# A change to a kernel

A Trainium2 kernel in raw Bass. Each change is traced through the code before it is run; then its result is given, and at the end why.

## The inputs

From the reference program:

~~~python
D_MODEL = 2048
BATCH = 1
SEQ = 256
DEPTH = 1
MIX_WIDTH = D_MODEL
SSM_WIDTH = MIX_WIDTH // 2
SSM_GROUP = 16
SSM_GROUPS = SSM_WIDTH // SSM_GROUP
SSM_STATE = 64
DT_MIN = 1e-3
DT_MAX = 1e-1
QK_NOPE_DIM = 128
QK_ROPE_DIM = 64
V_HEAD_DIM = 128
MLA_WIDTH = MIX_WIDTH - SSM_WIDTH
MLA_HEADS = MLA_WIDTH // V_HEAD_DIM
Q_LORA_RANK = D_MODEL // 4
KV_LORA_RANK = D_MODEL // 8
ROPE_THETA = 10000.0
Q_BLOCK = 128
IN_WIDTH = SSM_WIDTH + Q_LORA_RANK + KV_LORA_RANK + QK_ROPE_DIM
D_FF = ((8 * D_MODEL // 3 + 255) // 256) * 256
CONV_WIDTH = 3
RMS_EPS = 1e-6
_first_inputs = first_inputs
_narrow_inputs = first_inputs
CHUNK = 64
HEAD_DIM = 64
D_SSD = D_MODEL
D_RWKV = D_MODEL
D_MIX = D_SSD + D_RWKV
SSD_HEADS = D_SSD // HEAD_DIM
SSD_GROUPS = 4
SSD_HPG = SSD_HEADS // SSD_GROUPS
SSD_STATE = 128
CONV_WIDTH_2 = 4
D_XBC = D_SSD + 2 * SSD_GROUPS * SSD_STATE
RWKV_HEADS = D_RWKV // HEAD_DIM
DECAY_LORA = 96
AAA_LORA = 96
GATE_LORA = 256
GATED_NORM_EPS = 1e-5
def setup_inputs(seed=0):
    out = dict(first_inputs(seed))
    for name, value in second_inputs(seed + 1).items():
        if name != "x":
            out[name + "_2"] = value
    return out
def setup_inputs(seed=0):
    import zlib
    import numpy as np
    out = dict(_drawn_inputs(seed))
    spreads = {}
    factors = {}
    for name, (base, spread) in spreads.items():
        noise = np.random.default_rng([zlib.crc32(name.encode()), seed]).standard_normal(out[name].shape)
        drawn = base * np.exp(spread * noise) if base else spread * noise
        out[name] = __import__('jax').numpy.asarray(drawn.astype(out[name].dtype))
    for name, factor in factors.items():
        out[name] = (out[name] * factor).astype(out[name].dtype)
    return out
~~~

## The kernel

This version passes the check below. Parts that the changes do not touch are left out, as marked.

~~~python
import math
from contextlib import ExitStack
import numpy as np
import concourse.bass as bass
from concourse import mybir
F32 = mybir.dt.float32
F32R = mybir.dt.float32r
I32 = mybir.dt.int32
ALU = mybir.AluOpType
ACT = mybir.ActivationFunctionType
X = mybir.AxisListType.X
MUL, ADD, SUB, MAX, MIN = ALU.mult, ALU.add, ALU.subtract, ALU.max, ALU.min
T = 256
TH = 128
D = 2048
# ... lines 16 to 25 left out
NB = 4
# ... lines 27 to 67 left out
    def wait_ge(self, sem, value):
        if value > self.seen.get(sem.name, 0):
            self.seen[sem.name] = value
            self.e.wait_ge(sem, value)
# ... lines 72 to 80 left out
        self.reciprocal, self.tensor_reduce = e.reciprocal, e.tensor_reduce
# ... lines 82 to 124 left out
def timed(*items):
    n = 0
    for begin, g in items:
        while n < begin:
            n += 1
            yield
        for _ in g:
            n += 1
            yield
AFTER, PAIRS, ROUNDS = 25, 56, 20
def second_mixer(main, block, tail, after, *early):
    def heads(e):
        return timed(*((PAIRS + ROUNDS * b + 5 * e, chain(block(2 * b + e, 0), block(2 * b + e, 1))) for b in range(8)))
    tails = timed(*((PAIRS + ROUNDS * (i // 2 + 1) + 5 * (i % 2), tail(i)) for i in range(16)))
    afters = timed(*((AFTER + ROUNDS * b, after(b)) for b in range(8)))
    run(mix((main, 5), (heads(0), 1), (heads(1), 1), (tails, 1), (afters, 1), *((g, 1) for g in early)))
def first_mixer(main, pair, tables, output):
    pairs = [timed(*((6 * c + 3 * p, pair(c, p)) for c in range(8))) for p in range(2)]
# ... lines 143 to 148 stand in the diff
    norms = timed(*((36 + 3 * g, norm(g)) for g in range(4)))
    run(mix(*((g, 1) for g in more), (main, 1), (quads[0], 1), (quads[1], 1), (timed((3, turn)), 1), (norms, 1)))
def run(*gens):
# ... lines 152 to 165 left out
class Linear:
# ... lines 167 to 172 left out
        self.place = {}
# ... lines 174 to 189 left out
    def number(self, t):
        return self.n0 + t - self.t0
# ... lines 192 to 220 left out
    def __init__(self, count, chunks, weight, outs, n, eps, bank, late=False):
        self.chunks, self.weight, self.outs, self.n, self.eps, self.bank = chunks, weight, outs, n, eps, bank
        self.late = late
        self.id, self.q0, self.nk = len(count), sum(c.nk for c in count), len(chunks)
        self.x0 = sum(c.nk for c in count)
# ... lines 226 to 228 left out
def program(nc, d, out):
    with ExitStack() as ctx:
# ... lines 231 to 254 left out
        banks = [ctx.enter_context(nc.psum_tensor(f"bank{i}", [128, 512], F32))[:, :] for i in range(4)]
        b45 = ctx.enter_context(nc.psum_tensor("bank45", [128, 1024], F32))[:, :]
        banks += [b45[:, 0:512], b45[:, 512:1024]]
        b67 = ctx.enter_context(nc.psum_tensor("bank67", [128, 1024], F32))[:, :]
# ... lines 259 to 261 left out
        def signal(name):
            signals.append(Signal(ctx.enter_context(nc.semaphore(name))))
            return signals[-1]
        lin_pe = signal("lin_pe")
        hi_a, lo_v = signal("weight_hi_act"), signal("weight_lo_dve")
        norm_pe, norm_v, norm_a, norm_g = (signal(f"norm_{e}") for e in ("pe", "dve", "act", "pool"))
        ev_a, ev_v, res_v = signal("evacuated_act"), signal("evacuated_dve"), signal("residual_dve")
        once_v = signal("once_dve")
        s5_pe, s5_v, s5_a, s5_g = (signal(f"s5_{e}") for e in ("pe", "dve", "act", "pool"))
        mla_pe, mla_v, mla_a, mla_g = (signal(f"mla_{e}") for e in ("pe", "dve", "act", "pool"))
        glu_v, glu_a, glu_g = (signal(f"glu_{e}") for e in ("dve", "act", "pool"))
        sum_pe = signal("sum_pe")
        ffn_v, ffn_a, ffn_g = (signal(f"ffn_{e}") for e in ("dve", "act", "pool"))
        wkv_pe, wkv_v, wkv_a, wkv_g = (signal(f"wkv_{e}") for e in ("pe", "dve", "act", "pool"))
        dt_v, dt_a = signal("dt_dve"), signal("dt_act")
        ssd_pe, ssd_v, ssd_a, ssd_g = (signal(f"ssd_{e}") for e in ("pe", "dve", "act", "pool"))
        def landing(name):
            return ctx.enter_context(nc.semaphore(name))
        ld_cst, ld_vec = landing("ld_cst"), landing("ld_vec")
        ld_x = [landing(f"ld_x{i}") for i in range(4)]
        ld_c, ld_b = [landing("ld_cre"), landing("ld_cim")], [landing("ld_bre"), landing("ld_bim")]
        ld_bt = [landing("ld_btre"), landing("ld_btim")]
# ... lines 284 to 292 stand in the diff
            o, n = CST_AT[name]
            return cst[:, o + a:o + (n if b is None else b)]
        def W(name, i=0):
            o, n = VEC_AT[name]
            return vec[:, o + i:o + i + 1]
# ... lines 298 to 300 left out
        ident, ones, blk = C("ident"), C("ones"), C("blk")
# ... lines 302 to 304 left out
        ms, rr, rl = alloc(T), alloc(T), alloc(T)
# ... lines 306 to 374 left out
        rn4 = [alloc(2, 4) for _ in range(3)]
# ... lines 376 to 426 left out
        FOUR, TWO = (0, 1, 2, 3), (0, 1)
# ... lines 428 to 460 left out
        L_z = linear("w_z", 16, 16, TWO, lambda t: ssd_v["zs", t])
# ... lines 462 to 483 left out
        N_ssd = [Norm(norms, [z[:, 4 * g + i, :] for i in range(4)], ("ssd_norm_g_2", 4 * g),
# ... lines 485 to 487 left out
        N_last = Norm(norms, hchunks, ("norm_f_g_2", 0), hchunks, D, 1e-6, 7)
        def cut_of(N, i):
            return [norm_a["hi", N.x0 + i], (norm_g if N.on_pool(i) else norm_v)["lo", N.x0 + i]]
        def square_of(N, i):
            return xsq[:, i, :] if N is N_attn else (xb3 if N is N_two else sqb)[(N.q0 + i) % 2]
# ... lines 493 to 515 left out
        scale = float((128 + 64) ** -0.5)
        def tensor_program(pe):
            def linear(L, rhs, ready, *begin, free=(), done=None):
                for w in begin:
                    pe.wait_ge(*w)
                for what, t, kc, at_ in L.walk():
# ... lines 522 to 532 left out
                    elif what == "block":
                        j, w = at_
                        for r in ready(kc):
# ... lines 536 to 545 left out
                        if last or L.ends(t, kc):
                            m.then_inc(*lin_pe(*([("piece", j)] if L.ends(t, kc) else []),
                                               *([("tile", L.number(t))] if last else [])))
                    elif what == "done" and done:
                        done(t)
                    elif what == "step":
                        yield
# ... lines 553 to 558 stand in the diff
                for i in range(N.nk):
                    add_square(N, i)
            def add_total(N):
                pe.wait_ge(*(mla_g if N is N_mla else glu_g)["sum", 7])
                pe.matmul(banks[N.bank][:, 0:T], ones, total_of(N)[0], start=True, stop=True).then_inc(
                    *sum_pe((N.id,)))
            def squares(L, *Ns):
                return Lag(L, lambda t: None, lambda t: None, lambda t: [add_square(N, t) for N in Ns])
# ... lines 567 to 569 left out
            def first_squares():
                add_squares(N_attn)
# ... lines 572 to 636 left out
            def head(i):
                hd, hf = i // 2, i % 2
                n, b = 128 * (hf + 1), i % 4
                H = slice(hf * 128, hf * 128 + 128)
# ... lines 641 to 668 left out
            def mla():
# ... lines 670 to 672 left out
                pe.wait_ge(*norm_v["ms", N_q.id])
# ... lines 674 to 681 left out
                for hf in range(2):
                    for n in range(2):
# ... lines 684 to 686 left out
                        for k in range(2):
# ... lines 688 to 694 left out
                            if hf == 1 and n == 1:
                                m.then_inc(*lin_pe(("piece", j), *([("uv", hf, n)] if k else [])))
                            elif k:
                                m.then_inc(*lin_pe(("uv", hf, n)))
# ... lines 699 to 705 left out
            def spread(b, r):
                for hf in range(2):
                    for e in range(2):
                        m = pe.matmul(b[HALVES[e], hf * 128:hf * 128 + 128], r[:, hf, e:e + 1].broadcast_to([128, 64]),
                                      ident, start=True, stop=True)
                return m
            def prep(i):
# ... lines 713 to 740 left out
                spread(b, rn4[e]).then_inc(*wkv_pe(("rn", i)))
# ... lines 742 to 755 left out
            def block(i, hf):
# ... lines 757 to 767 left out
                pe.transpose(bA[:, 384:512], KK(i)[:, TS], ident).then_inc(*wkv_pe(("tk", i, hf)))
# ... lines 769 to 830 left out
            def tail(i):
# ... lines 832 to 849 left out
                spread(b2, rn4[2]).then_inc(*wkv_pe(("t4", i)))
# ... lines 851 to 880 left out
            def turn_dt():
# ... lines 882 to 885 left out
                for hf in range(2):
                    H = slice(hf * 128, hf * 128 + 128)
# ... lines 888 to 900 left out
            def turn_x(t0, t1):
                for t in range(t0, t1):
# ... lines 903 to 905 left out
                    for hf in range(2):
                        H = slice(hf * 128, hf * 128 + 128)
                        m = pe.transpose(b[:, H], xT[:, t, H], ident)
                    m.then_inc(*ssd_pe(("x", t)))
                    yield
            def quad(q):
                for i in (2 * q, 2 * q + 1):
# ... lines 913 to 915 left out
                    for e in range(2):
                        hd = 2 * i + e
                        m = pe.matmul(b[:, e * T:e * T + T], ident[96:128, 96 + hd:97 + hd].broadcast_to([32, 128]),
                                      cs_[96:128, :], start=True, stop=True)
                    m.then_inc(*ssd_pe(("sel", i)))
# ... lines 921 to 926 stand in the diff
                    pe.wait_ge(*ssd_v["xd", i])
                    if q:
                        pe.wait_ge(*ssd_v["s", i - 2])
# ... lines 930 to 932 left out
                    for e in range(2):
                        m = pe.matmul(yb[HALVES[e], 128:256], xd[:, 1, i * 128 + e * 64:i * 128 + e * 64 + 64],
                                      w[:, e, 256:384], start=False, stop=True)
# ... lines 936 to 942 stand in the diff
            for r in range(2):
                pe.wait_ge(ld_b[r], 16)
            before = chain(iter(range(1)),
# ... lines 946 to 949 left out
            run(linear(L_glu, nrhs, lambda kc: [glu_a["yhi", kc], glu_g["ylo", kc]],
                       free=[[res_v["mla", 14 + n]] for n in range(2)]))
# ... lines 952 to 966 left out
            second_mixer(main(), block, tail, after, iter(range(8)), last_squares(sums_),
                         timed((CLOSING, chain(turn_dt(), turn_cb(), turn_x(0, 13)))))
            gates = linear(L_z, nrhs, lambda kc: cut_of(N_two, kc), free=following(L_x[1], 7))
# ... lines 970 to 974 left out
            run(linear(L_outs, lambda kc: ysr[:, :, kc, :],
                       lambda kc: cut_of(N_ssd[kc // 4], kc % 4),
                       free=[[res_v["wkv", 12 + n]] for n in range(4)], done=sums_))
            for q in range(2):
                free = [[res_v["down2", 0, 12 + n] if q else res_v["ssd", 12 + n]] for n in range(4)]
                run(mix((linear(L_gu[q], nrhs, lambda kc: cut_of(N_ffn2, kc), free=free), 1),
                        (iter(()) if q else last_squares(sums_), 1)))
                if q:
                    sums_ = squares(L_down2[1], N_last)
# ... lines 984 to 989 stand in the diff
                while cuts[0] < min(j, len(weights.pieces)):
                    k = cuts[0]
                    cuts[0] += 1
                    v.wait_ge(*hi_a["hi", k])
                    v.tensor_tensor(lo_of(k), raw_of(k)[0], hi_of(k).bitcast(F32), SUB).then_inc(*lo_v(("lo", k)))
            def linear(L, done):
                for what, t, kc, at_ in L.walk():
                    if what == "piece" and L.step > 1:
                        cut_to(at_ + CUT)
                    elif what == "half" and L.step == 1:
                        cut_to(at_ + CUT - 1)
                    elif what == "done":
# ... lines 1002 to 1014 stand in the diff
                    if not isinstance(N.outs[i], tuple):
                        v.scalar_tensor_tensor(out=N.outs[i], in0=N.chunks[i], scalar=w, in1=rr, op0=MUL,
                                               op1=MUL).then_inc(*norm_v(("x", x)))
                        continue
                    if x >= 3:
                        v.wait_ge(*norm_a["hi", x - 3] if ("hi", x - 3) in norm_a.at else norm_v["x", x - 3])
                        v.wait_ge(*norm_g["lo", x - 3] if ("lo", x - 3) in norm_g.at else
                                  norm_v["lo" if ("lo", x - 3) in norm_v.at else "x", x - 3])
                    v.scalar_tensor_tensor(out=xb3[x % 3], in0=N.chunks[i], scalar=w, in1=rr, op0=MUL,
                                           op1=MUL).then_inc(*norm_v(("x", x)))
                    if not N.on_pool(i):
                        v.wait_ge(*norm_a["hi", x])
                        v.wait_ge(*norm_v.last)
                        v.tensor_tensor(N.outs[i][1], xb3[x % 3], N.outs[i][0].bitcast(F32), SUB).then_inc(
                            *norm_v(("lo", x)))
            def low(N):
                def lo(i):
                    v.wait_ge(*norm_a["hi", N.x0 + i])
# ... lines 1033 to 1036 left out
            def rate(N, *ready):
                for r in ready:
                    v.wait_ge(*r)
                v.wait_ge(*(sum_pe[N.id,] if N in (N_mla, N_ssm) else norm_pe["sq", N.q0 + N.nk - 1]))
                v.tensor_scalar(ms, banks[N.bank][:, 0:T], 1.0 / N.n, N.eps, MUL, ADD).then_inc(*norm_v(("ms", N.id)))
                v.wait_ge(*norm_v.last)
                v.reciprocal(rl, ms).then_inc(*norm_v(("rc", N.id)))
                yield
            def both_rates(*ready):
                for r in ready:
                    v.wait_ge(*r)
                v.wait_ge(*norm_pe["sq", N_two.q0 + 15])
                v.tensor_scalar(ms, banks[N_end.bank][:, 0:T], 1.0 / D, N_end.eps, MUL, ADD).then_inc(*norm_v())
                v.wait_ge(*norm_v.last)
                v.reciprocal(rr, ms).then_inc(*norm_v())
                v.wait_ge(*norm_v.last)
                v.scalar_tensor_tensor(out=rl, in0=banks[N_two.bank][:, 0:T], scalar=1.0 / D, in1=rr, op0=MUL,
                                       op1=MUL).then_inc(*norm_v())
                v.wait_ge(*norm_v.last)
                v.tensor_scalar(rl, rl, N_two.eps, None, ADD).then_inc(*norm_v())
                v.wait_ge(*norm_v.last)
                v.reciprocal(ms, rl).then_inc(*norm_v())
                v.wait_ge(*norm_v.last)
                v.tensor_tensor(rl, ms, rr, MUL).then_inc(*norm_v(("rc", N_two.id)))
# ... lines 1061 to 1063 left out
                v.wait_ge(*norm_a["rr", N_end.id])
                for i in range(16):
                    v.wait_ge(*norm_v["lo", N_two.x0 + i])
                    v.scalar_tensor_tensor(out=h[:, i, :], in0=h[:, i, :], scalar=W("final_norm_w", i), in1=rr, op0=MUL,
                                           op1=MUL).then_inc(*norm_v(("x", N_end.x0 + i)))
                    if i % 2:
                        yield
            def scaled(dst, bank, L, t, N, *name):
                v.wait_ge(*lin_pe["tile", L.number(t)])
                v.wait_ge(*norm_a["rr", N.id])
                v.tensor_tensor(dst, banks[bank][:, 0:T], rl, MUL).then_inc(*ev_v(name))
# ... lines 1075 to 1079 left out
            def residual(*key):
                def done(t):
                    L, n = key[-1], key[:-1]
                    v.wait_ge(*lin_pe["tile", L.number(t)])
                    v.wait_ge(*res_v.last)
                    bank = banks[L.banks[t % len(L.banks)]]
                    v.tensor_tensor(h[:, t, :], h[:, t, :], bank[:, 0:T], ADD).then_inc(*res_v())
                    v.wait_ge(*res_v.last)
                    v.tensor_tensor(h[:, t, :], h[:, t, :], bank[:, T:2 * T], ADD).then_inc(*res_v((*n, t)))
                return done
            def rated(N, *key):
                def done(t):
                    L, n = key[-1], key[:-1]
                    x = xb3[t % 2]
                    v.wait_ge(*lin_pe["tile", L.number(t)])
                    v.wait_ge(*norm_a["rr", N.id])
                    v.wait_ge(*res_v.last)
                    v.tensor_tensor(x, banks[L.banks[t % len(L.banks)]][:, 0:T], rl, MUL).then_inc(*res_v())
                    v.wait_ge(ld_x2[t // 8], 16)
                    v.wait_ge(*res_v.last)
                    v.tensor_tensor(h[:, t, :], h[:, t, :], x, ADD).then_inc(*res_v((*n, t)))
# ... lines 1101 to 1116 left out
            def s5_params():
# ... lines 1118 to 1136 left out
                v.reciprocal(k["den"], k["den"]).then_inc(*s5_v())
# ... lines 1138 to 1184 left out
            def s5_k0():
                yield
                v.wait_ge(*s5_pe["k0"])
                v.tensor_tensor(K0.rearrange("p c (q o) -> p c q o", q=4),
                                banks[4][:, 0:256].rearrange("p (c o) -> p c o", c=8).unsqueeze(2).broadcast_to(
                                    [128, 8, 4, 32]),
                                C("bm4").unsqueeze(1).unsqueeze(3).broadcast_to([128, 8, 4, 32]), MUL).then_inc(
# ... lines 1192 to 1366 left out
            def raw_shift(L, t, ps):
# ... lines 1368 to 1373 left out
                v.tensor_tensor(shp[x % 2], ps[:, 0:T], rl, MUL).then_inc(*wkv_v(("raw", x)))
# ... lines 1375 to 1384 left out
            def small(t):
                raw_shift(L_sm, t, bank_of(L_sm, t))
                if t == 0:
                    R = slice(96, 128)
                    v.wait_ge(*wkv_v.last)
                    v.tensor_scalar(scr[0][R, :], shp[0][R, :], W("dtb")[R, :], None, ADD).then_inc(*wkv_v(("dt",)))
# ... lines 1391 to 1395 left out
            def steps_dt():
# ... lines 1397 to 1409 left out
                v.reciprocal(w, w).then_inc(*dt_v())
# ... lines 1411 to 1435 left out
                v.tensor_tensor_scan(cs_[R, :], C("ones", 0, 1)[R, :].broadcast_to([32, T]), p, 0.0, MUL,
                                     ADD).then_inc(*dt_v(("cs",)))
# ... lines 1438 to 1445 left out
            def prep(i):
# ... lines 1447 to 1459 left out
                v.reciprocal(rn[:, :, 0:2], rn[:, :, 0:2]).then_inc(*wkv_v(("rn", i)))
# ... lines 1461 to 1490 left out
            def solve(b):
# ... lines 1492 to 1499 left out
                for e in range(2):
                    bk = banks[2 + e][:, :].rearrange("p (j t) -> p t j", j=4)
                    for c in range(4):
                        Q = slice(32 * c, 32 * c + 32)
                        v.tensor_tensor(XA[Q, :, e:8:2], bk[Q, 32 * c:32 * c + 32, :],
                                        s32[Q, :].unsqueeze(2).broadcast_to([32, 32, 4]), MUL).then_inc(
# ... lines 1506 to 1512 left out
            def block(i, hf):
# ... lines 1514 to 1524 left out
                v.tensor_tensor(mk.rearrange("p e a b -> p e (a b)"),
                                pair_.rearrange("p (e x) -> p e x", e=2)[:, :, 0:384],
                                m3.unsqueeze(1).broadcast_to([128, 2, 384]), MUL).then_inc(*wkv_v(("mk", i, hf)))
# ... lines 1528 to 1555 left out
            def tail(i):
# ... lines 1557 to 1572 left out
                v.reciprocal(rn, rn).then_inc(*wkv_v(("t4", i)))
# ... lines 1574 to 1579 left out
                v.tensor_scalar(s1, s1, W("rwkv_gn_w_2", i), W("rwkv_gn_b_2", i), MUL, ADD).then_inc(*wkv_v())
# ... lines 1581 to 1584 left out
            def gated(t):
                v.wait_ge(*lin_pe["tile", L_g2[t // 2].number(t // 2 * 2 + 1)])
                v.wait_ge(*wkv_v["out", t])
                v.tensor_tensor(VV(t), VV(t), bank_of(L_g2[t // 2], t), MUL).then_inc(*wkv_v(("gate", t)))
            def conv4(t):
                s, ps = cvb[t % 2], shp[t % 2]
                L = L_x[t >= 6] if t < 16 else L_bc
                v.wait_ge(*lin_pe["tile", L.number(t)])
# ... lines 1593 to 1598 left out
                v.tensor_tensor(ps, bank_of(L, t)[:, 0:T], rl, MUL).then_inc(*ssd_v(("raw", t)))
                v.wait_ge(*ssd_v.last)
                v.wait_ge(*ssd_a["id", t])
# ... lines 1602 to 1647 left out
            def quad(q):
# ... lines 1649 to 1662 left out
                for i in (2 * q, 2 * q + 1):
                    w = sw[i % 2]
                    v.wait_ge(*ssd_a["w", i])
                    v.wait_ge(*ssd_v["cb", i // 4])
                    v.tensor_tensor(w, w, cbm[:, i // 4, :].unsqueeze(1).broadcast_to([128, 2, 384]), MUL).then_inc(
# ... lines 1668 to 1673 stand in the diff
                                           in1=banks[4 + i % 2][:, 0:T], op0=MUL, op1=ADD).then_inc(*ssd_v(("s", i)))
                for i in (2 * q, 2 * q + 1):
                    v.wait_ge(*ssd_v["s", i])
# ... lines 1677 to 1679 left out
            def halves_of_y():
                for n in range(2):
                    for i in range(8 * n, 8 * n + 8, 2):
                        v.wait_ge(*ssd_a["vv", i])
                        v.tensor_tensor(vvr[:, 1, i, :], yl[:, i, :], vvr[:, 0, i, :].bitcast(F32), SUB).then_inc(
                            *ssd_v(("vv", i)))
                    yield
            def norm_ssd(g):
# ... lines 1688 to 1695 stand in the diff
            v.tensor_scalar(omm, vec[:, o0:o0 + 52], -1.0, 1.0, MUL, ADD).then_inc(*once_v(("omm",)))
            v.tensor_tensor(w12, WR("final_norm_w"), WR("norm1_g_2"), MUL).then_inc(*once_v(("w12",)))
            run(s5_params())
# ... lines 1699 to 1717 left out
            for q in range(2):
                up = Lag(L_up[q], sum_up, conv)
                run(mix((linear(L_up[q], up), 1), (iter(()) if q else rate(N_ffn, ev_v.last), 1)))
# ... lines 1721 to 1729 left out
            second_mixer(main(), block, tail, after, steps_dt(), both_rates(ffn_v.last),
                         timed((CLOSING, chain(turn_dt(), turn_cb(), turn_x(0, 13)))))
            def z_done(t):
                if t == 5:
                    for b in (6, 7):
                        v.wait_ge(st_y[b % 3], 16 * (b // 3 + 1))
# ... lines 1736 to 1745 stand in the diff
            for q in range(2):
                up = Lag(L_gu[q], sum_gate_up, gate_up)
# ... lines 1748 to 1754 stand in the diff
                while cuts[0] < min(j, len(weights.pieces)):
                    k = cuts[0]
                    cuts[0] += 1
                    src, landed = raw_of(k)
                    a.wait_ge(*landed)
                    if k >= CUT:
                        a.wait_ge(*lin_pe["piece", k - CUT])
                    a.activation(hi_of(k), src, ACT.Copy).then_inc(*hi_a(("hi", k)))
            def linear(L, done):
                for what, t, kc, at_ in L.walk():
                    if what == "piece":
# ... lines 1766 to 1770 left out
            def square(N, i, *ready):
                q = N.q0 + i
                for r in ready:
                    a.wait_ge(*r)
                if N is N_two:
                    if i >= 2:
                        a.wait_ge(*norm_pe["sq", q - 2])
                    a.activation(square_of(N, i), N.chunks[i], ACT.Square, scale=W("final_norm_w", i)).then_inc(
                        *norm_a(("sq", q)))
                    return
                a.wait_ge(*(glu_v["y2", 7] if N is N_ffn and i < 2 else norm_pe["sq", q - 2]))
                a.activation(square_of(N, i), N.chunks[i], ACT.Square).then_inc(*norm_a(("sq", q)))
            def high(N, i):
                a.activation(N.outs[i][0], N.chunks[i], ACT.Copy, scale=weight_of(N, i)).then_inc(
                    *norm_a(("hi", N.x0 + i)))
            def rate(N):
                a.wait_ge(*norm_v["rc", N.id])
                a.activation(rl, rl, ACT.Sqrt).then_inc(*norm_a(("rr", N.id)))
                yield
            def norm(N):
                a.wait_ge(*norm_v["rc", N.id])
                a.activation(rr, rr, ACT.Sqrt).then_inc(*norm_a(("rr", N.id)))
                for i in range(N.nk):
                    if isinstance(N.outs[i], tuple):
                        a.wait_ge(*norm_v["x", N.x0 + i])
                        a.activation(N.outs[i][0], xb3[(N.x0 + i) % 3], ACT.Copy).then_inc(*norm_a(("hi", N.x0 + i)))
            def copy_out(dst, bank, L, t, *name):
                a.wait_ge(*lin_pe["tile", L.number(t)])
                a.activation(dst, banks[bank][:, 0:T], ACT.Copy).then_inc(*ev_a(name))
            def s5_params():
# ... lines 1801 to 1806 left out
                a.activation(k["sh"], k["r"], ACT.Sin, scale=0.5).then_inc(*s5_a(("phi", "half")))
            def s5_ab():
                for _ in range(5):
                    yield
                for r in range(2):
                    for n in range(2):
                        a.wait_ge(*s5_pe["abT", r, n])
                        a.activation(Bw1[r][:, 4 * n:4 * n + 4, :].rearrange("p a b -> p (a b)"),
                                     banks[4 + 2 * r + n][:, :], ACT.Copy).then_inc(*s5_a(("abT", r, n)))
# ... lines 1816 to 1822 left out
            def s5_tables(c):
# ... lines 1824 to 1827 left out
                for q, low_ in zip(tabs[c % 2], (low_cs, low_sn)):
                    a.activation(q[:, :, 0:16], low_[:, NB * c:NB * c + NB, :], ACT.Copy).then_inc(
                        *s5_a(*([("low", c)] if low_ is low_sn else [])))
                yield
                for lv in (5, 6):
# ... lines 1833 to 1836 left out
                    for e in range(NB):
                        a.activation(tmpA[:, e, 0:n], tabs[c % 2][1][:, e, 0:n], ACT.Copy,
                                     scale=pws[:, lv + 1, NB * c + e:NB * c + e + 1]).then_inc(
                            *s5_a(*([("ta", c, lv)] if e == NB - 1 else [])))
                    yield
            def angles():
# ... lines 1843 to 1845 left out
                a.activation(ash, ar_, ACT.Sin, scale=0.5).then_inc(*mla_a(("rope", "half")))
                yield
            def head(i):
# ... lines 1849 to 1859 left out
                a.activation(dg4[i % 4], ident, ACT.Copy, scale=s4[:, 3:4]).then_inc(*mla_a(("dg", i)))
# ... lines 1861 to 1865 left out
                a.activation(sb_[:, 0:n], banks[b][:, 0:n], ACT.Copy).then_inc(*mla_a(("pT", i)))
                yield
                a.wait_ge(*mla_pe["o", i])
                a.activation(o[:, hd, hf * 128:(hf + 1) * 128], banks[b][:, 0:128], ACT.Copy).then_inc(
                    *mla_a(("o", i)))
            def mla():
                a.wait_ge(*lin_pe["tile", L_kpe.number(0)])
# ... lines 1873 to 1884 left out
                for hf in range(2):
                    for n in range(2):
                        a.wait_ge(*lin_pe["uv", hf, n])
                        a.activation(vt[:, hf, n * 512:(n + 1) * 512], banks[n][:, :], ACT.Copy).then_inc(
                            *ev_a(("v", hf, n)))
                    yield
            def mla_out():
# ... lines 1892 to 1896 left out
                a.wait_ge(*norm_v["lo", N_mla.x0 + 7])
                a.wait_ge(*norm_a.last)
                a.wait_ge(*mla_g["sum", 7])
                a.dma_start(h[:, 8:16, :], d["xT"][:, 8:16, :]).then_inc(ld_x2[1], 16)
                yield from rate(N_mla)
                def cut_y(t):
                    if t < 14 and t % 2:
                        a.wait_ge(*s5_a["y", t // 2])
                        a.activation(hnr[:, 0, t // 2, :], y[:, t // 2, :], ACT.Copy).then_inc(*glu_a(("yhi", t // 2)))
                yield from linear(L_out, cut_y)
            def squaring(L, *key):
                Ns, key = key[0], key[1:]
# ... lines 1909 to 1914 stand in the diff
            def half_up(t):
                a.wait_ge(*lin_pe["tile", L_up[t // 44].number(t)])
                if t >= 4:
                    a.wait_ge(*ffn_v["cv", t - 4])
                a.activation(sums[t % 4], banks[t % 4][:, T:2 * T], ACT.Copy).then_inc(*ffn_a(("half", t)))
            def conv(t):
# ... lines 1921 to 1926 left out
                a.activation(s, sums[t % 4], ACT.Identity, bias=W("ffn_conv_b", j + 44 * val),
                             scale=W("cw2", j + 44 * val)).then_inc(*ffn_a(("id", t)))
            def gated_conv(t):
# ... lines 1930 to 1934 left out
                else:
                    a.wait_ge(*ffn_g["mul", j])
                    a.activation(far[:, 0, j % 22, :], s, ACT.Copy).then_inc(*ffn_a(("hi", j)))
            def half_gate_up(t):
                a.wait_ge(*lin_pe["tile", L_gu[t // 44].number(t)])
                if t >= 4:
                    a.wait_ge(*(ffn_v["gu", t - 4] if t % 2 else ffn_a["gu", t - 4]))
                a.activation(sums2[t % 4], banks[t % 4][:, T:2 * T], ACT.Copy).then_inc(*ffn_a(("half2", t)))
# ... lines 1943 to 1950 left out
            def gate_up(t):
                j = t // 2
                if t % 2:
                    a.wait_ge(*ffn_v["gu", t])
                    if j == 22:
                        a.wait_ge(*lin_pe["tile", L_down2[0].number(15)])
                    a.activation(far[:, 0, j % 22, :], cvs2[j % 4], ACT.Copy).then_inc(*ffn_a(("hi2", j)))
            shifts = [0]
            def shift(dst, col, R, *ready):
# ... lines 1960 to 1968 left out
                a.activation(dst, src, ACT.Copy, scale=omm[R, col:col + 1]).then_inc(*wkv_a(("sh", x)))
            def small(t):
# ... lines 1971 to 1979 left out
                elif t > 1:
# ... lines 1981 to 1983 left out
                    a.activation(gdr[:, 0, t - 2, :], scr[5], ACT.Copy).then_inc(*wkv_a(("gd", t - 2)))
            def steps_dt():
# ... lines 1986 to 1992 left out
                a.activation(sm2[R, :], W("alog")[R, :], ACT.Exp).then_inc(*dt_a(("alog",)))
# ... lines 1994 to 2001 left out
            def prep(i):
# ... lines 2003 to 2007 left out
                a.activation(s4, KK(i), ACT.Square, scale=W("rwkv_k_k_2", i)).then_inc(*wkv_a(("kk", i)))
                yield
                a.wait_ge(*wkv_pe["wa", i])
                a.activation(s1, b[:, 0:T], ACT.Sigmoid, bias=W("rwkv_w0_2", i)).then_inc(*wkv_a(("w", i)))
                a.activation(s2, b[:, T:2 * T], ACT.Sigmoid, bias=W("rwkv_a0_2", i)).then_inc(*wkv_a(("a", i)))
                yield
                a.wait_ge(*wkv_v["cum", i])
                a.activation(pb[:, :, 1:33], s3.rearrange("p (a b) -> p a b", b=32), ACT.Exp,
                             scale=-math.exp(-0.5)).then_inc(*wkv_a())
                yield
                a.wait_ge(*wkv_a.last)
                a.activation(s3, s3, ACT.Exp, scale=math.exp(-0.5)).then_inc(*wkv_a(("pi", i)))
                yield
                a.wait_ge(*wkv_v["rn", i])
                a.activation(rn[:, :, 0:2], rn[:, :, 0:2], ACT.Sqrt).then_inc(*wkv_a(("rn", i)))
# ... lines 2023 to 2025 left out
                a.activation(s4, s2, ACT.Identity, bias=omka[:, i:i + 1], scale=W("rwkv_k_a_2", i)).then_inc(
# ... lines 2027 to 2032 left out
            def block(i, hf):
# ... lines 2034 to 2039 left out
                a.activation(tk[:, TA:, :].rearrange("p a b -> p (a b)"), bA, ACT.Copy).then_inc(*wkv_a(("tk", i, hf)))
# ... lines 2041 to 2043 left out
                for c in range(4):
                    Q = slice(32 * c, 32 * c + 32)
                    a.activation(bkx[e_][Q, :, c, :], tk[Q, TB:, :], ACT.Copy).then_inc(
# ... lines 2047 to 2049 left out
                a.activation(tk[:, TZ, :], bB[:, 0:128], ACT.Copy).then_inc(*wkv_a(("az", i, hf)))
                yield
                a.wait_ge(*wkv_pe["wu", i, hf])
                a.activation(wu[e_], bA[:, 0:256], ACT.Copy).then_inc(*wkv_a(("wu", i, hf)))
# ... lines 2054 to 2056 left out
                for c in range(4):
                    R, sn = HALVES[1], sbd[2 * e_ + (c + 1) % 2]
                    if c == 3:
# ... lines 2060 to 2062 left out
                        a.activation(ybs[e_][:, TS], bA[:, 0:128], ACT.Copy).then_inc(*wkv_a(("y", i, hf)))
                    a.wait_ge(*wkv_pe["s", i, hf, c])
                    a.activation(sn[R, R], bB[R, R], ACT.Copy, scale=PL[R, i, hf * 4 + c:hf * 4 + c + 1]).then_inc(
                        *wkv_a(("s", i, hf, c)))
                    yield
            def tail(i):
# ... lines 2069 to 2073 left out
                a.activation(rn4[2][:, :, 0:2], rn4[2][:, :, 0:2], ACT.Sqrt).then_inc(*wkv_a(("t4", i)))
# ... lines 2075 to 2081 left out
            def conv4(L, dst):
                def done(t):
                    s = cvb[t % 2]
                    a.wait_ge(*ssd_v["raw", t])
                    a.activation(s, shp[t % 2], ACT.Identity, bias=W("ssd_conv_b_2", t),
                                 scale=W("dw3", t)).then_inc(*ssd_a(("id", t)))
# ... lines 2088 to 2125 left out
                        a.activation(z[:, i, :], z[:, i, :], ACT.Silu).then_inc(*ssd_a(("z", i)))
            def load_y():
                for b in (5, 6, 7):
                    a.wait_ge(st_y[b % 3], 16 * (b // 3 + 1))
# ... lines 2130 to 2153 stand in the diff
            for i in range(16):
                a.wait_ge(ld_x[i // 4], 16)
                high(N_attn, i)
            cut_to(CUT - 1)
            run(mix((linear(L_in, lambda t: None), 1), (chain(rate(N_attn), s5_ab()), 1)))
# ... lines 2159 to 2162 left out
            a.activation(hnr[:, 0, 7, :], y[:, 7, :], ACT.Copy).then_inc(*glu_a(("yhi", 7)))
            def glu(t):
                a.wait_ge(*lin_pe["tile", L_glu.number(t)])
                if t >= 2:
                    a.wait_ge(*glu_v["y2", t - 2])
                a.activation(sqb[t % 2], banks[t % 4][:, 0:T], ACT.Sigmoid, bias=W("ssm_b_glu", t)).then_inc(
# ... lines 2169 to 2179 left out
            for q in range(2):
                if q:
                    a.wait_ge(*lin_pe["tile", L_down[0].number(15)])
                up = Lag(L_up[q], half_up, conv, gated_conv)
                run(mix((linear(L_up[q], up), 1), (iter(()) if q else rate(N_ffn), 1)))
# ... lines 2185 to 2188 left out
            def both_rates():
                a.wait_ge(*norm_v["rc", N_two.id])
                a.activation(rl, rl, ACT.Sqrt).then_inc(*norm_a(("rr", N_two.id)))
                a.activation(rr, rr, ACT.Sqrt).then_inc(*norm_a(("rr", N_end.id)))
                for _ in range(12):
                    yield
                a.wait_ge(*norm_v["x", N_end.x0 + 15])
                a.dma_start(d["hsave"], h).then_inc(st_h, 16)
                for _ in range(8):
                    yield
                a.wait_ge(st_h, 16)
                a.dma_start(w2s[0:96, :], d["w2"]).then_inc(ld_w2, 16)
# ... lines 2201 to 2207 stand in the diff
            for q in range(2):
                up = Lag(L_gu[q], half_gate_up, gate, gate_up)
                run(mix((linear(L_gu[q], up), 1), (iter(()) if q else rate(N_ffn2), 1)))
                up.tail()
# ... lines 2212 to 2218 stand in the diff
                    if what == "done" and done:
                        done(t)
                    elif what == "step":
                        yield
            def norm(N):
                for i in range(N.nk):
                    if isinstance(N.outs[i], tuple) and N.on_pool(i):
                        x = N.x0 + i
                        g.wait_ge(*norm_a["hi", x])
                        g.tensor_tensor(N.outs[i][1], xb3[x % 3], N.outs[i][0].bitcast(F32), SUB).then_inc(
                            *norm_g(("lo", x)))
            def s5_params():
# ... lines 2231 to 2233 left out
                zr, nr, ni, are, aim = (k[n].unsqueeze(2).broadcast_to([128, 32, 32])
# ... lines 2235 to 2239 left out
                g.wait_ge(*norm_pe["sq", N_attn.q0 + 15])
# ... lines 2241 to 2298 left out
            def mla():
                g.wait_ge(*lin_pe["tile", L_kpe.number(0)])
# ... lines 2301 to 2308 left out
            def sum_squares(sig, N, i):
                total, sq = total_of(N)
                g.tensor_tensor(sq if i else total, N.chunks[i], N.chunks[i], MUL).then_inc(*sig())
                g.wait_ge(*sig.last)
                if i:
                    g.tensor_tensor(total, total, sq, ADD).then_inc(*sig(("sum", i)))
# ... lines 2315 to 2349 left out
            def solve(b):
# ... lines 2351 to 2356 left out
                for r in range(31):
# ... lines 2358 to 2360 left out
                    g.tensor_tensor(prod, XB[:, r + 1:32, r:r + 1].broadcast_to([128, n, r + 1]),
                                    XX[:, r:r + 1, 0:r + 1].broadcast_to([128, n, r + 1]), MUL).then_inc(*wkv_g())
# ... lines 2363 to 2367 left out
            def main():
                yield from linear(L_sm, small)
                for b in range(8):
                    if b == 0:
                        g.wait_ge(*norm_v["lo", N_two.x0 + 15])
                        for q in (XA, *gt, *bkx, *sbd):
                            g.memset(q, 0.0).then_inc(*wkv_g(*([("zero",)] if q is sbd[-1] else [])))
# ... lines 2375 to 2393 left out
            for i in range(16):
                g.wait_ge(ld_x[i // 4], 16)
                g.tensor_tensor(xsq[:, i, :], h[:, i, :], h[:, i, :], MUL).then_inc(*norm_g(("sq", N_attn.q0 + i)))
# ... lines 2397 to 2411 left out
            g.wait_ge(ld_y, 16)
# ... lines 2413 to 2415 left out
                    *ssd_g(("vv", i)))
            for k in range(4):
                norm(N_ssd[k])
# ... lines 2419 to 2424 stand in the diff
                r = i % RAW
                if i >= RAW:
                    s.wait_ge(*hi_a["hi", weights.ends[i - RAW]])
# ... lines 2428 to 2441 left out
            s.wait_ge(*norm_v["lo", N_attn.x0 + 15])
            s.wait_ge(*norm_g["sq", N_attn.q0 + 15])
            for r in range(2):
                s.dma_start(bT[r], d[("btre", "btim")[r]]).then_inc(ld_bt[r], 16)
# ... lines 2446 to 2452 stand in the diff
        vector_program(Vector(Idle()))
        scalar_program(Scalar(Idle()))
        pool_program(Pool(Idle()))
# ... lines 2456 to 2509 left out
    K, N = w.shape
# ... lines 2511 to 2614 left out
~~~

## The check

Each version is built for the chip and then run in the instruction-level simulator with its race detector on. The run must end, and the outputs must be finite and agree with the reference within bounds. A version can fail by a data race, a semaphore race, a deadlock, NaN or inf, wrong values, a read of memory that it has not written, or a refusal by the build. The simulator fills memory that was never written with NaN and refuses most reads of bytes that still belong to an earlier tile. The race detector takes semaphore waits and drains, with what follows from them, as order. Queue order serves between TensorE's matmuls and transposes, except in the row-tile case below; on another engine it does not order a compute instruction's write after an earlier compute instruction's read, whatever the distance. It also counts as data races, when nothing orders them, two engines on one PSUM bank and 32-partition quadrant, reads included; two matmuls from different row tiles of one tiling mode into one bank and quadrant; and two Pool instructions in which different Q7 cores both read or both write the same 16 partitions, the cores being counted from each operand's start partition. A wait on an engine's compute instruction covers its earlier compute instructions. Most reads of SBUF or PSUM bytes last written under another tensor's name are refused, padding included.

## Change 1, to the kernel above

~~~diff
--- before.py
+++ after.py
@@ -143,6 +143,7 @@
     ahead = timed(*((6 * c + 1, tables(c + 1)) for c in range(7)))
     outs = timed(*((6 * c + 9, output(c)) for c in range(8)))
     run(mix((main, 1), (pairs[0], 1), (pairs[1], 1), (ahead, 1), (outs, 1)))
+SHARED = (1, 3, 6, 9, 11, 13)
 CLOSING = PAIRS + 8 * ROUNDS + 12
 def last_mixer(main, quad, turn, norm, *more):
     quads = [timed(*((8 * j + 4 * p, quad(2 * j + p)) for j in range(4))) for p in range(2)]
@@ -284,9 +285,11 @@
         ld_raw = [landing(f"ld_raw{i}") for i in range(RAW)]
         ld_pos, ld_w2, ld_a2 = landing("ld_pos"), landing("ld_w2"), landing("ld_a2")
         ld_x2 = [landing(f"ld_x_again{n}") for n in range(2)]
-        st_h, ld_h, ld_y = landing("st_h"), landing("ld_h"), landing("ld_y")
+        st_h, ld_y = landing("st_h"), landing("ld_y")
+        ld_h = [landing(f"ld_h{n}") for n in range(4)]
         st_y = [landing(f"st_y{i}") for i in range(3)]
         st_out = landing("st_out")
+        last_pe, last_a = signal("last_pe"), signal("last_act")
         cst = alloc(NCST)
         vec = alloc(NVEC)
         def C(name, a=0, b=None):
@@ -553,6 +556,12 @@
             def add_square(N, i):
                 q = N.q0 + i
                 pe.wait_ge(*(norm_g if N is N_attn else norm_a)["sq", q])
+                if N is N_last:
+                    for hf in range(2):
+                        m = pe.matmul(banks[6 + hf][:, 0:1], square_of(N, i)[:, hf * 128:hf * 128 + 128],
+                                      ones[:, 0:1], start=i == 0, stop=i == N.nk - 1)
+                    m.then_inc(*norm_pe(("sq", q)))
+                    return
                 pe.matmul(banks[N.bank][:, 0:T], ones, square_of(N, i), start=i == 0,
                           stop=i == N.nk - 1).then_inc(*norm_pe(("sq", q)))
             def add_squares(N):
@@ -921,6 +930,7 @@
                 yield
                 yield
                 yield
+                yield
                 for i in (2 * q, 2 * q + 1):
                     yb, w = banks[4 + i % 2], sw[i % 2]
                     pe.wait_ge(*ssd_v["w", i])
@@ -936,7 +946,11 @@
                     m.then_inc(*ssd_pe(("y", i)))
                 yield
             def norm_ssd(g):
-                add_squares(N_ssd[g])
+                yield
+                for n in range(2):
+                    for i in range(2):
+                        add_square(N_ssd[g], 2 * n + i)
+                    yield
                 yield
             pe.wait_ge(ld_cst, 16)
             run(mix((linear(L_in, nrhs, lambda kc: cut_of(N_attn, kc)), 1), (chain(first_squares(), s5_setup()), 1)))
@@ -984,6 +998,12 @@
                 run(linear(L_down2[q], frhs, lambda kc: [ffn_a["hi2", kc], ffn_g["lo2", kc]],
                            free=[[L_gu[q].freed(44 * q + 40 + n)] for n in range(4)], done=sums_ if q else None))
             run(last_squares(sums_))
+            pe.wait_ge(*norm_a["rr", N_last.id])
+            for n in range(2):
+                for hf in range(2):
+                    m = pe.matmul(banks[6 - n][:, hf * 128:hf * 128 + 128],
+                                  rn4[0][:, 0, hf:hf + 1].broadcast_to([128, 128]), ident, start=True, stop=True)
+                m.then_inc(*last_pe(("rate", n)))
         def vector_program(v):
             cuts, turned = [0], set()
             def cut_to(j):
@@ -1002,13 +1022,15 @@
                         done(t)
                     elif what == "step":
                         yield
-            def norm(N, *ready):
-                for r in ready:
-                    v.wait_ge(*r)
+            def norm(N):
+                norm_rate(N)
+                norm_outs(N)
+            def norm_rate(N):
                 v.wait_ge(*norm_pe["sq", N.q0 + N.nk - 1])
                 v.tensor_scalar(ms, banks[N.bank][:, 0:T], 1.0 / N.n, N.eps, MUL, ADD).then_inc(*norm_v(("ms", N.id)))
                 v.wait_ge(*norm_v.last)
                 v.reciprocal(rr, ms).then_inc(*norm_v(("rc", N.id)))
+            def norm_outs(N):
                 v.wait_ge(*norm_a["rr", N.id])
                 for i in range(N.nk):
                     x, w = N.x0 + i, W(N.weight[0], N.weight[1] + i)
@@ -1668,6 +1690,7 @@
                         *ssd_v(("w", i)))
                 yield
                 yield
+                yield
                 for i in (2 * q, 2 * q + 1):
                     v.wait_ge(*ssd_pe["y", i])
                     v.scalar_tensor_tensor(out=sw2[i % 2], in0=xT[:, i, :], scalar=W("dskip", i),
@@ -1688,8 +1711,11 @@
                 if g == 0:
                     v.wait_ge(*ssd_g["vv", 15])
                     v.wait_ge(*ssd_v.last)
-                norm(N_ssd[g])
-                yield
+                yield
+                yield
+                norm_rate(N_ssd[g])
+                yield
+                norm_outs(N_ssd[g])
             v.wait_ge(ld_cst, 16)
             v.wait_ge(ld_vec, 16)
             o0 = VEC_AT["mu_r"][0]
@@ -1736,10 +1762,10 @@
                 v.wait_ge(*lin_pe["tile", L_z.number(t)])
                 v.tensor_tensor(z[:, t, :], banks[t % 2][:, 0:T], rl, MUL).then_inc(*ssd_v(("zs", t)))
             def sum_done(t):
-                v.wait_ge(ld_h, 16)
+                v.wait_ge(ld_h[t // 4], 16)
                 residual("wkv", L_outr)(t)
             last_mixer(chain(linear(L_z, z_done), linear(L_outr, sum_done)), quad, turn_x(13, 16), norm_ssd,
-                       timed((32, halves_of_y())))
+                       timed((31, halves_of_y())))
             out = Lag(L_outs, residual("ssd", L_outs), lambda t: None, low(N_ffn2))
             run(linear(L_outs, out))
             out.tail()
@@ -1748,7 +1774,16 @@
                 run(mix((linear(L_gu[q], up), 1), (iter(()) if q else rate(N_ffn2, ssd_v.last), 1)))
                 up.tail()
                 run(linear(L_down2[q], residual("down2", q, L_down2[q])))
-            norm(N_last, res_v.last)
+            b6, r2 = banks[6][:, 0:T], rn4[0][:, 0, 0:2]
+            v.wait_ge(*norm_pe["sq", N_last.q0 + 15])
+            v.tensor_scalar(r2, b67[:, 0:1024:512], 1.0 / D, N_last.eps, MUL, ADD).then_inc(*norm_v(("ms", N_last.id)))
+            v.wait_ge(*norm_v.last)
+            v.reciprocal(r2, r2).then_inc(*norm_v(("rc", N_last.id)))
+            v.wait_ge(*last_pe["rate", 0])
+            for i in range(16):
+                if i not in SHARED:
+                    v.scalar_tensor_tensor(out=h[:, i, :], in0=h[:, i, :], scalar=W("norm_f_g_2", i), in1=b6, op0=MUL,
+                                           op1=MUL).then_inc(*norm_v(("x", N_last.x0 + i)))
         def scalar_program(a):
             cuts = [0]
             def cut_to(j):
@@ -1909,6 +1944,10 @@
                 def chunk(t):
                     for N in Ns:
                         square(N, t, res_v[(*key, t)])
+                    if Ns[0] is N_last and t in SHARED:
+                        a.wait_ge(*norm_a.last)
+                        a.activation(h[:, t, :], h[:, t, :], ACT.Copy, scale=W("norm_f_g_2", t)).then_inc(
+                            *last_a(("w", t)))
                     if Ns[-1].late:
                         high(Ns[-1], t)
                 return Lag(L, lambda t: None, chunk)
@@ -2130,24 +2169,27 @@
                 a.dma_start(yl, d["ysave"]).then_inc(ld_y, 16)
                 yield
             def halves_of_y():
-                a.wait_ge(*lin_pe["tile", L_z.number(15)])
                 a.wait_ge(ld_y, 16)
                 for n in range(2):
+                    a.wait_ge(*lin_pe["piece", L_z.place[15, 8 * n + 7][0]])
                     for i in range(8 * n, 8 * n + 8):
                         a.activation(vvr[:, 0, i, :], yl[:, i, :], ACT.Copy).then_inc(*ssd_a(("vv", i)))
                     yield
-            def load_h():
-                a.wait_ge(*ssd_v["s", 15])
-                a.dma_start(h, d["hsave"]).then_inc(ld_h, 16)
+            def load_h(n):
+                H = slice(4 * n, 4 * n + 4)
+                a.wait_ge(*ssd_v["s", 4 * n + 3])
+                a.dma_start(h[:, H, :], d["hsave"][:, H, :]).then_inc(ld_h[n], 16)
                 yield
             def norm_ssd(g):
                 if g == 0:
                     a.wait_ge(*ssd_v["vv", 14])
                     a.wait_ge(*ssd_g["vv", 15])
-                for i in range(4):
-                    square(N_ssd[g], i, ssd_v["y", 4 * g + i])
+                for n in range(2):
+                    for i in (2 * n, 2 * n + 1):
+                        square(N_ssd[g], i, ssd_v["y", 4 * g + i])
+                    yield
+                yield
                 norm(N_ssd[g])
-                yield
             a.wait_ge(ld_cst, 16)
             a.wait_ge(ld_vec, 16)
             s5_params()
@@ -2201,7 +2243,7 @@
                 a.dma_start(a2s[0:96, :], d["a2"]).then_inc(ld_a2, 16)
             second_mixer(main(), block, tail, after, steps_dt(), both_rates())
             last_mixer(chain(linear(L_z, z_done), linear(L_outr, lambda t: None)), quad, iter(range(3)), norm_ssd,
-                       timed((6, load_y()), (32, halves_of_y())), timed((33, load_h())))
+                       timed((6, load_y()), (31, halves_of_y())), timed(*((8 * n + 10, load_h(n)) for n in range(4))))
             chunks = squaring(L_outs, (N_ffn2,), "ssd")
             run(linear(L_outs, chunks))
             chunks.tail()
@@ -2212,7 +2254,11 @@
                 chunks = squaring(L_down2[q], (N_last,), "down2", 1) if q else lambda t: None
                 run(linear(L_down2[q], chunks))
             chunks.tail()
-            norm(N_last)
+            r2 = rn4[0][:, 0, 0:2]
+            a.wait_ge(*norm_v["rc", N_last.id])
+            a.activation(r2, r2, ACT.Sqrt).then_inc(*norm_a(("rr", N_last.id)))
+            a.wait_ge(*last_pe["rate", 1])
+            a.activation(rl, banks[5][:, 0:T], ACT.Copy).then_inc(*last_a(("rate",)))
         def pool_program(g):
             def linear(L, done=None):
                 for what, t, kc, at_ in L.walk():
@@ -2419,6 +2465,10 @@
             for q in range(2):
                 run(linear(L_gu[q], gate_up))
                 run(linear(L_down2[q]))
+            g.wait_ge(*last_a["rate"])
+            for i in SHARED:
+                g.wait_ge(*last_a["w", i])
+                g.tensor_tensor(h[:, i, :], h[:, i, :], rl, MUL).then_inc(*norm_g(("x", N_last.x0 + i)))
         def sync_program(s):
             def load(i):
                 src, n = weights.loads[i]
@@ -2446,7 +2496,8 @@
             for i in range(RAW, len(weights.loads)):
                 load(i)
             for i in range(0, 16, 4):
-                s.wait_ge(*norm_v["x", N_last.x0 + i + 3])
+                for k in range(i, i + 4):
+                    s.wait_ge(*(norm_g if k in SHARED else norm_v)["x", N_last.x0 + k])
                 s.dma_start(out[:, i:i + 4, :], h[:, i:i + 4, :]).then_inc(st_out, 16)
             s.wait_ge(st_out, 64)
         tensor_program(Tensor(Idle()))
~~~

### Trace

1. Hunks in order.
- `SHARED = (1, 3, 6, 9, 11, 13)`: chunks of the last norm given to ScalarE and Pool.
- `ld_h` becomes four semaphores; new signals `last_pe`, `last_a`.
- PE `add_square`, N_last: squares as stationary operand, `ones[:, 0:1]` moving, into `banks[6 + hf][:, 0:1]`.
- PE `quad`: one more yield.
- PE `norm_ssd`: squares added two a step.
- PE end: `rn4[0]` spread into `banks[6 - n]`, signals `("rate", n)`.
- DVE `norm` split into `norm_rate`, `norm_outs`; `ready` dropped.
- DVE `quad`: one more yield. DVE `norm_ssd`: staged.
- DVE `sum_done` waits `ld_h[t // 4]`; `halves_of_y` at 31.
- DVE end: rate in `r2` from `b67[:, 0:1024:512]`; ten chunks of `h` scaled by bank 6.
- ACT `squaring`: SHARED chunks of `h` scaled in place.
- ACT `halves_of_y`: waits a piece, not tile 15. `load_h(n)`: four DMAs. `norm_ssd` staged; new start steps.
- ACT end: Sqrt on `r2`, bank 5 copied to `rl`.
- Pool end: SHARED chunks times `rl`. Sync: four waits per store.

2. Column sums. `lhsT` is `[128, 128]` (features by tokens), `rhs` is `[128, 1]`, output `[128, 1]`: the sum of squares of token `hf*128 + p` on partition p. hf=0 goes to bank 6, hf=1 to bank 7. Each bank holds one group, `start` at i=0, `stop` at i=15, so neither `start` clears the other's bits. The old norm used bank 7 only. Is bank 6 still read when the first write lands? That write waits `norm_a["sq", q]`, which follows `res_v["down2", 1, 0]`. That wait covers earlier DVE work, and the ACT signal covers earlier ACT work, so mixer readers of bank 6 are finished. The bank list of `L_down2` is left out; the `free=` lists of four and `banks[t % 4]` in `half_gate_up` point to banks 0 to 3.

3. Rate on DVE. `b67[:, 0:1024:512]` picks columns 0 and 512 of `bank67`: column 0 of banks 6 and 7, both written in step 2. Shape `[128, 2]` matches `rn4[0][:, 0, 0:2]` of `alloc(2, 4)`. One PSUM input, fp32. It waits `norm_pe["sq", q0 + 15]`, attached to the hf=1 matmul; the Trainium skill, "TensorE: Matmul & The Clock Gate", states that matmuls finish in program order, so hf=0 is covered. Reciprocal waits `norm_v.last`; ACT Sqrt waits `("rc", N_last.id)`. Result: 1/sqrt(mean + eps). Earlier readers of `rn4[0]` are PE `spread` and the `prep` steps, all ahead of the matmul waited on. Whether later tensors alias these bytes is in left-out lines.

4. Spread. PE waits `norm_a["rr", N_last.id]`. `lhsT[k, m] = r2[k, hf]`, times `ident`: `out[m, t] = r2[t, hf]`, so column `hf*128 + t` holds that token's rate on every partition. n=0 writes bank 6, n=1 bank 5, columns 0:256. Does `start=True` of hf=1 harm hf=0? It clears bits, not data, and nothing accumulates afterwards. Does the write race the DVE read of bank 6 column 0? Chain: `ms`, `rc` (DVE), `rr` (ACT), PE wait. Ordered. Bank 5 was last read by DVE at `("s", 15)`, long before `rc`. A step-0 stationary operand has only the partition dimension and one broadcast dimension, a form the code uses in `spread`; width 128 is within the array.

5. Final readers of PSUM. DVE reads bank 6 after `("rate", 0)` while PE writes bank 5: different banks. ACT reads bank 5 after `("rate", 1)`. No two engines share a bank. ACT writes `rl`: its last DVE readers precede `rc`, which ACT waited on; its own Sqrt of `rate(N_ffn2)` was waited on by DVE consumers before that.

6. Dropped `res_v.last` wait. Does DVE scale `h[:, i]` before the residual add ends? `res_v["down2",1,i]` → ACT square i → PE `("sq", q0+15)` → DVE wait. The chain also puts ACT's read of `h[:, i]` ahead of the DVE in-place write. Sixteen squares all precede `("sq", q0+15)`.

7. In-place scale on ACT, t = 1, 3, 6, 9, 11, 13. `square` reads `h[:, t]`, then `a.wait_ge(*norm_a.last)` waits for that very square before the write: the same-engine write-after-read is guarded. The DVE residual on tile t is covered by the wait inside `square`. Pool waits `last_a["rate"]` and `("w", i)`, then forms `h*w*rl`, the same product as DVE. Pool instructions start at partition 0 on both operands, each core on its own 16 partitions; different chunks are written.

8. Stores. i=0 waits x0+0 (DVE), +1 (Pool), +2 (DVE), +3 (Pool); i=12 waits 12, 14, 15 on DVE and 13 on Pool. Each name is signalled exactly once. `st_out` still reaches 4×16 = 64.

9. `load_h(n)`. Starts at steps 10, 18, 26, 34. Quad q starts at `8*(q//2) + 4*(q%2)`; `("s", 4n+3)` comes from q = 2n+1, start 8n+4. The printed DVE yields before `s` are now three plus left-out ones, and the PE gained one as well; on ACT the Exp for `("w", 4n+3)` is issued in quad 2n+1 from step 8n+4, before step 8n+10, provided ACT's quad is short, which is left out. What does the DMA overwrite? The old wait on `("s", 15)` suggests `xT` shares `h`; chunks 4n..4n+3 are then read by the `s` instruction and by `turn_x` transposes, which precede `("y", i)` in PE order, and `s` waits on `y`. Whether other tensors live in `h` is in left-out lines. Each DMA has its own semaphore, reaching 16; `sum_done(t)` waits `ld_h[0]` at t=0, `ld_h[1]` at t=7, `ld_h[3]` at t=15.

10. `halves_of_y` on ACT. It writes `vvr[:, 0, i]`, i in 8n..8n+7, after the piece holding `(15, 7)` or `(15, 15)` of `L_z`. `L_z` reads `nrhs(kc)`; tile 15 is the last tile, so the piece with kc=7 ends the reads of chunks 0..7, and the piece with kc=15 ends all reads. Can step 31 deadlock? PE needs `hi_a` cuts, issued CUT pieces ahead in ACT's `linear`, and `("zs", 13)` from DVE at the main step. DVE's halves at 31 wait ACT `vv`; `zs` for tile 13 comes earlier in the walk. Steps per tile and `place` are left out, so the count cannot be finished; nothing printed forms a cycle.

11. `norm_ssd(g)`, start s = 36 + 3g. ACT: squares 0,1 at s, 2,3 at s+1, `norm` at s+3. PE: adds at s+1, s+2. DVE: `norm_rate` at s+2, `norm_outs` at s+3. Square 2 waits PE add 0 (s+1), which waits only square 0. Group g+1 starts at s+3, and `timed` runs it after g ends: ACT issues `norm(g)` first, then squares. Does PE's `start` for g+1 overwrite the bank before `ms` of g read it? PE add waits ACT square of g+1, which follows ACT's wait on `rc` of g. Ordered. `rr` rewrite by `norm_rate(g+1)`: it waits PE, which follows ACT's wait on `norm_v["x", last]` in `norm(g)`, the last reader of `rr`, since `outs` are tuples per `cut_of`. `ms` rewrite follows `rc` through the same chain.

12. Weighing. No printed line gives an unordered access or a cycle. The riskiest new access is ACT's in-place write of `h[:, t, :]`, closed by `a.wait_ge(*norm_a.last)`; next are the early `load_h(n)` writes, closed by `ssd_v["s", 4n+3]` if only `xT` shares those bytes. Retimed steps leave a possible deadlock in unseen lines. The forecast is a pass.

Verdict before the run: it passes the check (chance of passing: 66 in 100).

### Result

The version passed the check. It also gave the right result on a Trainium2 chip.

## Why change 1 passed

A near version failed with a data race:

~~~text
PsumBankConflict: PSUM bank conflict (core 0): Activation READ(bank67) and the earlier DVE READ(bank67) both use PSUM bank 6, partitions 0-31, and nothing orders them: the earlier instruction is DVE instruction #3443 and engine Activation is only synchronized with DVE instructions through #3433.
[cut]
~~~

From that version to this one:

~~~diff
--- before.py
+++ after.py
@@ -1000,8 +1000,9 @@
             run(last_squares(sums_))
             pe.wait_ge(*norm_a["rr", N_last.id])
-            for hf in range(2):
-                m = pe.matmul(banks[6][:, hf * 128:hf * 128 + 128], rn4[0][:, 0, hf:hf + 1].broadcast_to([128, 128]),
-                              ident, start=True, stop=True)
-            m.then_inc(*last_pe(("rate",)))
+            for n in range(2):
+                for hf in range(2):
+                    m = pe.matmul(banks[6 - n][:, hf * 128:hf * 128 + 128],
+                                  rn4[0][:, 0, hf:hf + 1].broadcast_to([128, 128]), ident, start=True, stop=True)
+                m.then_inc(*last_pe(("rate", n)))
         def vector_program(v):
             cuts, turned = [0], set()
@@ -1779,5 +1780,5 @@
             v.wait_ge(*norm_v.last)
             v.reciprocal(r2, r2).then_inc(*norm_v(("rc", N_last.id)))
-            v.wait_ge(*last_pe["rate"])
+            v.wait_ge(*last_pe["rate", 0])
             for i in range(16):
                 if i not in SHARED:
@@ -2257,6 +2258,6 @@
             a.wait_ge(*norm_v["rc", N_last.id])
             a.activation(r2, r2, ACT.Sqrt).then_inc(*norm_a(("rr", N_last.id)))
-            a.wait_ge(*last_pe["rate"])
-            a.activation(rl, banks[6][:, 0:T], ACT.Copy).then_inc(*last_a(("rate",)))
+            a.wait_ge(*last_pe["rate", 1])
+            a.activation(rl, banks[5][:, 0:T], ACT.Copy).then_inc(*last_a(("rate",)))
         def pool_program(g):
             def linear(L, done=None):
~~~

The easiest place to break was the end of the last norm, where VectorE and ScalarE both need the spread rate out of PSUM. The rule comes from the Trainium skill, "PSUM — Partial Sum Buffer": two engines on one bank and 32-partition quadrant collide, reads against reads included, and the colliding readers mostly get wrong data. The check counts the same as a race.

In the near version both engines waited on `last_pe["rate"]` and read `banks[6]`. The message names an Activation read and an earlier DVE read of `bank67`, bank 6, partitions 0-31, DVE instruction #3443, with Activation synchronized only through #3433. By the lines that differ, the pair is `a.activation(rl, banks[6][:, 0:T], ACT.Copy)` and a `scalar_tensor_tensor` with `in1=b6`. ScalarE's last wait on VectorE, `norm_v["rc", N_last.id]`, precedes those ten reads, so it does not cover them.

The ten DVE reads also stand in the passing version. They are protected by `banks[6 - n]`, which writes the rate twice: bank 6 for VectorE after `("rate", 0)`, bank 5 for ScalarE after `("rate", 1)`. While VectorE reads bank 6, TensorE writes bank 5. Its overwrite of bank 6 follows the `ms` read through `rc` and `rr`. Message and skill page agree. The near version on a chip: not run.

The trace in hindsight. The forecast was right. Step 5 decided it: bank 6 for DVE, bank 5 for ACT. Step 12 ranked ACT's in-place write and `load_h(n)` as riskiest, whereas the near version failed on the shared bank.

Step 9 holds in "The printed DVE yields before `s` are now three": the hunk prints three, of which one is new, and "start 8n+4" and loads at 10, 18, 26, 34 hold; only the count's role was unproven.

Step 11 is false in "PE: adds at s+1, s+2" for every group after g = 0. The PE `norm_ssd` keeps its last `yield` and so yields four times, while the groups start three steps apart; `timed` then begins each later group one step later still, and the adds of group g come at s+1+g and s+2+g. The order that step 11 derives rests on the semaphore waits, so its conclusion stands.

Steps 2 (banks of `L_down2`), 3 and 9 (aliasing of `rn4[0]` and `h`), 10 (steps per tile) and 11 (tuple `outs`) rested on left-out lines or inference. The pass settles the deadlock and aliasing doubts for the check.

To carry over. When a change splits the consumers of one PSUM result between VectorE and ScalarE, check the bank each one reads: a shared wait on the producer does not order the two readers, so they need separate banks or quadrants, or a wait between them.
